# A change to a kernel

A Trainium2 kernel in Tile for eight cores. Each change is traced through the code before it is run; then its result is given, and at the end why.

## The inputs

From the reference program:

~~~python
D_MODEL = 1024
BATCH = 1
SEQ = 1024
DEPTH = 1
D_PLE = 256
RET_HEAD_DIM = 128
RET_WIDTH = D_MODEL // 2
RET_HEADS = RET_WIDTH // RET_HEAD_DIM
RET_CHUNK = 128
RWKV_HEAD_DIM = 64
RWKV_WIDTH = D_MODEL - RET_WIDTH
RWKV_HEADS = RWKV_WIDTH // RWKV_HEAD_DIM
DECAY_LORA = 64
AAA_LORA = 64
GATE_LORA = 128
D_FF = ((8 * D_MODEL + 3 * 256 - 1) // (3 * 256)) * 256
RET_COLS = 4 * RET_WIDTH
RWKV_COLS = 3 * RWKV_WIDTH + DECAY_LORA + AAA_LORA + GATE_LORA
IN_COLS = RET_COLS + RWKV_COLS
NORM_EPS = 1e-6
RET_GN_EPS = 1e-5
RWKV_GN_EPS = 64e-5
kernel_name = "hybrid_retention_rwkv7_parallel_heads"
_first_inputs = setup_float32
_narrow_inputs = setup_float32
~~~

The reference program's inputs, by name, type and shape, before any split over the cores:

~~~text
x: bfloat16 [1, 1024, 1024]
p: bfloat16 [1, 1, 1024, 256]
norm_mix_w: bfloat16 [1, 1024]
w_in: bfloat16 [1, 1024, 3840]
ret_norm_w: bfloat16 [1, 512]
rw_mu: bfloat16 [1, 1792]
rw_w0: bfloat16 [1, 512]
rw_w2: bfloat16 [1, 64, 512]
rw_a0: bfloat16 [1, 512]
rw_a2: bfloat16 [1, 64, 512]
rw_g2: bfloat16 [1, 128, 512]
rw_k_k: bfloat16 [1, 512]
rw_k_a: bfloat16 [1, 512]
rw_r_k: bfloat16 [1, 8, 64]
rw_ln_w: bfloat16 [1, 512]
rw_ln_b: bfloat16 [1, 512]
w_o: bfloat16 [1, 1024, 1024]
norm_ffn_w: bfloat16 [1, 1024]
w_gate: bfloat16 [1, 1024, 2816]
w_up: bfloat16 [1, 1024, 2816]
w_down: bfloat16 [1, 2816, 1024]
norm_ple_w: bfloat16 [1, 1024]
w_ple_gate: bfloat16 [1, 1024, 1024]
w_ple_up: bfloat16 [1, 256, 1024]
final_norm_w: bfloat16 [1024]
~~~

## The kernel

This version passes the check below. Parts that the changes do not touch are left out, as marked.

~~~python
from contextlib import ExitStack
import numpy as np
import ml_dtypes
import concourse.bass as bass
from concourse import mybir
from concourse.libnrt import PhysicalAddress
from concourse.replica_groups import get_dma_mask_from_physical, logical_to_physical_core_id
BF = mybir.dt.bfloat16
F32 = mybir.dt.float32
ALU = mybir.AluOpType
ACT = mybir.ActivationFunctionType
ALL8 = ("core_a", "core_b", "hbm")
GROUPS = [list(range(8))]
LC = 0.5 * float(np.exp(-0.5))
# ... lines 15 to 28 left out
def _constants():
    bf = ml_dtypes.bfloat16
    i = np.arange(128)
    ident = np.eye(128, dtype=np.float32)
# ... lines 33 to 35 left out
    lt = (i[:, None] < i[None, :]).astype(np.float32)
    le = (i[:, None] <= i[None, :]).astype(np.float32)
# ... lines 38 to 43 left out
    idc = np.concatenate([ident[:64, :64], ident[:64, :64]], axis=0)
# ... lines 45 to 60 left out
def kernel(tc, ins, outs):
    nc = tc.nc
    out = outs[0]
    V, S, G, PE, SP = nc.vector, nc.scalar, nc.gpsimd, nc.tensor, nc.sync
    pid = nc.partition_id()
# ... lines 66 to 70 left out
    def mm(o, l, r, start=True, stop=True, skip=False):
        return PE.matmul(o, lhsT=l, rhs=r, start=start, stop=stop, skip_group_check=skip)
# ... lines 73 to 86 left out
    with wpool as wp, pool as kp, ExitStack() as wu_stack, tc.psum_pool(name="ps1", bufs=1) as pp:
# ... lines 88 to 94 left out
        vecf = kp.tile([128, 40], F32, name="vecf")
# ... lines 96 to 100 left out
        eps = kp.tile([128, 4], F32, name="eps")
        fnw = kp.tile([128, 1024], BF, name="fnw")
        ident = pack[:, 0:128]
        rotm = pack[:, 128:256]
        lt = pack[:, 256:384]
        le = pack[:, 384:512]
# ... lines 107 to 110 left out
        idc = pack[:, 834:898]
# ... lines 112 to 115 left out
        with tc.sbuf_pool(name="p1", bufs=1) as p1, ExitStack() as pm_stack:
            pm = pm_stack.enter_context(tc.sbuf_pool(name="pm", bufs=1, side="right"))
# ... lines 118 to 133 left out
            rnw = p1.tile([128, 512], BF, name="rnw")
# ... lines 135 to 191 left out
            wur = ins["w_up"][0].rearrange("(k p) f -> p k f", p=128)
            def wload(dst, src, kn=4, window=2, lo=0, hi=2816):
                for f0 in range(lo, hi, 512):
                    fn = min(512, 2816 - f0)
                    for k in range(0, 8, kn):
                        wdma(dst[:, k : k + kn, f0 : f0 + fn], src[:, k : k + kn, f0 : f0 + fn], window)
            wload(wg, wgr, 4, 3)
            wdma(fnw[:], ins["final_norm_w"].rearrange("(o d) -> o d", o=1).partition_broadcast(128))
            if True:
                def bank(n, b, dt=F32, w=512):
                    return pp.tile([128, w], dt, name=n, tag=f"b{b}", bufs=1)
                class Two:
                    def __init__(self, n, b):
                        self.t = [bank(f"{n}_{h}", b + h) for h in range(2)]
                    def __getitem__(self, idx):
                        p, f = idx
                        h = f.start // 512
                        return self.t[h][p, f.start - 512 * h : f.stop - 512 * h]
                ALLP = slice(0, 128)
                xnA = pm.tile([128, 9, 8, 128], BF, name="xnA")
# ... lines 212 to 238 left out
                with tc.collective(replica_groups=GROUPS, shared_outs=[xnA[:, 1:9], lrA[:, 1:9]], sems=3) as cc:
                    inc0 = cc.remote_dma_broadcast_einops(xnA[:, 1:9, 0:4], xnO[:, 0:4], remote_sem=cc.sems[0], repeat="R p k t -> S p R k t")
                    inc1 = cc.remote_dma_broadcast_einops(lrA[:, 1:9], lrO[:], remote_sem=cc.sems[1], repeat="R p t -> S p R t")
                    inc2 = cc.remote_dma_broadcast_einops(xnA[:, 1:9, 4:8], xnO[:, 4:8], remote_sem=cc.sems[2], repeat="R p k t -> S p R k t")
                    cc.wait_inc(cc.sems[0], inc0, acquire=[xnA[:, 1:9, 0:4]])
                    cc.wait_inc(cc.sems[1], inc1, acquire=[lrA[:, 1:9]])
                    cc.wait_inc(cc.sems[2], inc2, acquire=[xnA[:, 1:9, 4:8]])
                gw = p1.tile([128, 512], BF, name="gw")
                gth = p1.tile([128, 512], BF, name="gth", tag="s_kn", bufs=1)
# ... lines 248 to 250 left out
                S.activation(gth[:], psg[:], ACT.Tanh, scale=0.5)
                S.copy(gw[:], psg[:])
                G.tensor_scalar(gth[:], gth[:], 0.5, 0.5, op0=ALU.mult, op1=ALU.add)
                G.tensor_tensor(gw[:], gw[:], gth[:], op=ALU.mult)
                pva = bank("pva", 3, BF, 40)
                PE.transpose(pva[:, 0:6], va[:], ident[0:6, 0:6])
                om = p1.tile([128, 10], F32, name="om")
                V.tensor_scalar(om[:, 1:3], pva[:, 0:2], -1.0, 1.0, op0=ALU.mult, op1=ALU.add)
                V.tensor_copy(vecf[:, 1:3], pva[:, 0:2])
                V.tensor_scalar(om[:, 4:6], pva[:, 2:4], 0.5, None, op0=ALU.mult)
# ... lines 261 to 267 stand in the diff
                    V.tensor_copy(vecf[:, 3:4], pvr[:, 0:1])
                    V.tensor_copy(vecf[:, 7:9], pvr[:, 1:3])
                    V.tensor_scalar(om[:, 3:4], vecf[:, 3:4], -1.0, 1.0, op0=ALU.mult, op1=ALU.add)
# ... lines 271 to 276 stand in the diff
                    for _ in range(min(n, len(queue))):
                        queue.pop(0)()
                def proj_one(dst, w, h, k):
                    mm(
                        dst[:].rearrange("p (r t) -> p r t", r=4),
                        w[:, k, 0:128],
                        xnA[:, 1 + 4 * h : 5 + 4 * h, k, :],
# ... lines 284 to 289 left out
                def wt(n):
                    return p1.tile([128, 512], BF, name=n, tag="s_" + n, bufs=1)
                def c64(n, tag, bufs=2):
                    return p1.tile([128, 8, 64], BF, name=n, tag=tag, bufs=bufs)
                def flat(t):
                    return t[:].rearrange("p c t -> p (c t)")
                def f32(n):
                    return p1.tile([128, 512], F32, name=n, tag="f", bufs=6)
                def s1(n):
# ... lines 299 to 308 stand in the diff
                k_ = p1.tile([128, 512], BF, name="k_")
                vtok = p1.tile([128, 8, 128], BF, name="vtok")
                Wa = p1.tile([128, 8, 128], BF, name="Wa")
                gd = p1.tile([128, 128], F32, name="gd")
                gdb = p1.tile([128, 128], BF, name="gdb")
                n2 = p1.tile([128, 2, 4], F32, name="n2")
# ... lines 315 to 320 stand in the diff
                def q_proj(nm, w, b, k):
                    if k == 0:
                        psqk[nm] = bank("ps" + nm, b)
                    mm(
                        psqk[nm][:].rearrange("p (r t) -> p r t", r=4),
                        w[:, k, 0:128],
                        xnA[:, bass.ds(1 + 4 * (pid % 2), 4), k, :],
# ... lines 328 to 330 left out
                    if k == 7:
                        raw[nm] = pm.tile([128, 512], BF, name="raw" + nm)
                        S.copy(raw[nm][:], psqk[nm][:])
                def products(nm, E):
                    rc = pm.tile([128, 512], BF, name="rc" + nm)
                    rs2 = pm.tile([128, 512], BF, name="rs" + nm)
                    E.tensor_tensor(rc[:], raw[nm][:], trig[:, 0:512], op=ALU.mult)
                    E.tensor_tensor(rs2[:], raw[nm][:], trig[:, 512:1024], op=ALU.mult)
                    rot[nm] = (rc, rs2)
                mine = p1.tile([128, 2, 512], BF, name="mine")
                rr = p1.tile([128, 2, 2, 512], BF, name="rr")
                def rope(n, nm, sc, b):
                    rc, rs2 = rot[nm]
                    pr = bank("pr" + nm, b)
                    mm(pr[:], ident, rc[:], stop=False)
                    mm(pr[:], rotm, rs2[:], start=False)
                    S.activation(mine[:, n, :], pr[:], ACT.Copy, scale=sc)
                def chunk(n, c):
                    return rr[:, c // 4, n, (c % 4) * 128 : (c % 4) * 128 + 128]
                def swap_halves():
                    with tc.collective(replica_groups=GROUPS, shared_outs=[rr[:]], sems=1, alternate_barrier_sems=True) as cc:
                        for arm in tc.SwitchCoreId([mybir.EngineType.Pool]):
                            rank = arm.logical % 8
                            total = 0
                            for other in (rank ^ 1, rank):
                                phys = logical_to_physical_core_id(arm.logical - rank + other, arm.node_id_4)
                                pa = PhysicalAddress.from_phys(phys)
                                cc.remote_dma(
                                    rr[:, rank % 2],
                                    mine[:],
                                    remote_sem=cc.sems[0],
                                    pid=pa.pnc,
                                    routing_id=pa.rid,
                                    dma_engine_mask=get_dma_mask_from_physical(arm.pa.phys, phys),
# ... lines 365 to 375 stand in the diff
                        mm(psd[:, 1:129], w5g[:, k, :], xnO[:, k, :], start=(k == 0), stop=(k == 7))
                    for k in range(8):
                        mm(psd[:, 0:1], w5g[:, k, :], prevc[:, k : k + 1], start=(k == 0), stop=(k == 7))
                    S.activation(gd[:], psd[:, 1:129], ACT.Copy, scale=om[:, 2:3])
                    return psd
                def gd_finish(psd):
                    V.scalar_tensor_tensor(gd[:], psd[:, 0:128], vecf[:, 2:3], gd[:], op0=ALU.mult, op1=ALU.add)
                    S.activation(gd[:], gd[:], ACT.Tanh, scale=0.5)
                    V.tensor_scalar(gdb[:], gd[:], 0.5, 0.5, op0=ALU.mult, op1=ALU.add)
                mats = {}
                def masked(nm, lh, rh, mask, b, halves=(0, 1)):
                    if nm not in mats:
                        mats[nm] = p1.tile([128, 8, 128], BF, name=nm + "T", tag="m_" + nm, bufs=1)
                    dst = mats[nm]
                    for g in halves:
                        psm = bank(f"psm{nm}{g}", b + g)
                        for c in range(4 * g, 4 * g + 4):
                            H, t0 = where(c)
                            T = slice(t0, t0 + 128)
# ... lines 395 to 401 stand in the diff
                            G.tensor_tensor(dst[:, G4], dst[:, G4], mb, op=ALU.mult)
                def low_block(X21):
# ... lines 404 to 413 stand in the diff
                        PE.transpose(pta[:, j * 128 : (j + 1) * 128], at[:, j * 128 : (j + 1) * 128], ident)
                    V.tensor_tensor(
                        Wa[:, :, 0:64].rearrange("p (g j) f -> p g j f", g=2),
                        pta[:].rearrange("p (j g f) -> p g j f", j=4, g=2),
                        n2[:].unsqueeze(3).broadcast_to([128, 2, 4, 64]),
                        op=ALU.mult,
                    )
                def w_values():
# ... lines 422 to 428 stand in the diff
                        PE.transpose(ptt[:, j * 128 : (j + 1) * 128], src[:, j * 128 : (j + 1) * 128], ident)
                    tk = p1.tile([128, 4, 128], BF, name=nm)
                    S.copy(tk[:].rearrange("p j f -> p (j f)"), ptt[:])
                    mats[nm] = tk
                def where(c):
                    g, j = divmod(c, 4)
                    return slice(64 * g, 64 * g + 64), j * 128
                def block_mm(dst, lh, rh, start=True):
                    for c in range(8):
                        for b in range(2):
                            B = slice(64 * b, 64 * b + 64)
                            mm(dst[B, c * 64 : c * 64 + 64], lh[B, c, :], rh[B, c, :], start=start, skip=not start)
# ... lines 441 to 443 left out
                def shift5(h):
                    C = slice(h * 512, (h + 1) * 512)
                    V.tensor_scalar(t5[:, C], lrf[:, 128 + 512 * h : 640 + 512 * h], om[:, 1:2], None, op0=ALU.mult)
                    V.tensor_scalar(h5[:, C], lrf[:, 127 + 512 * h : 639 + 512 * h], vecf[:, 1:2], None, op0=ALU.mult)
                    V.tensor_tensor(h5[:, C], h5[:, C], t5[:, C], op=ALU.add)
                    S.activation(h5[0:64, C], h5[0:64, C], ACT.Tanh)
                def scale4(s, h):
                    P, H = slice(64 * s, 64 * s + 64), slice(64 * h, 64 * h + 64)
                    S.activation(t4[s][H, :], ps4[h][P, :], ACT.Copy, scale=om[P, 0:1])
                def shift4(s, h):
                    P, H = slice(64 * s, 64 * s + 64), slice(64 * h, 64 * h + 64)
                    hh = (r_, k_)[s]
                    if h == 0:
                        V.tensor_copy(hh[H, 0:1], t4[s][H, 0:1])
                    else:
                        V.scalar_tensor_tensor(hh[H, 0:1], ps4[0][P, 511:512], vecf[P, 0:1], t4[s][H, 0:1], op0=ALU.mult, op1=ALU.add)
                    V.scalar_tensor_tensor(hh[H, 1:512], ps4[h][P, 0:511], vecf[P, 0:1], t4[s][H, 1:512], op0=ALU.mult, op1=ALU.add)
                def lora(h):
                    H = slice(64 * h, 64 * h + 64)
                    mm(psz[H, :], wa2[0:64, :], h5[0:64, h * 512 : (h + 1) * 512])
                    mm(psa[H, :], wa2[64:128, :], h5[64:128, h * 512 : (h + 1) * 512])
                shift5(0)
                shift5(1)
                psz = bank("psz", 4)
                psa = bank("psa", 5)
                for h in range(2):
# ... lines 470 to 514 stand in the diff
                V.tensor_scalar(n2[:], pn[:, 0:8].rearrange("p (j h) -> p h j", h=2), 1e-24, None, op0=ALU.max)
                V.reciprocal(n2[:], n2[:])
                n2c = n2[:].rearrange("p h j -> p (h j)")
                n2b = n2c.unsqueeze(2).broadcast_to([128, 8, 64])
                V.tensor_tensor(M2[:], gtc.unsqueeze(1).broadcast_to([128, 8, 64]), n2b, op=ALU.mult)
                P2 = slice(64, 128)
                X = c64("x0", "X")
                psx = [bank(f"psx{g}", 4 + g) for g in range(2)]
                for g in range(2):
                    for c in range(4 * g, 4 * g + 4):
                        H, t0 = where(c)
                        for b in range(2):
                            T = slice(t0 + 64 * b, t0 + 64 * b + 64)
                            mm(psx[g][64 * b : 64 * b + 64, (c % 4) * 64 : (c % 4) * 64 + 64], at[H, T], bt[H, T])
# ... lines 529 to 535 stand in the diff
                        B = slice(64 * b, 64 * b + 64)
# ... lines 537 to 549 stand in the diff
                V.tensor_tensor(TT[:], XT[:], idc.unsqueeze(1).broadcast_to([128, 8, 64]), op=ALU.add)
                fil(3)
                psX, psXT = bank("psX", 2), bank("psXT", 3)
                psT = bank("psT", 4)
                for lev in range(1, 6):
                    block_mm(psX, XT, X)
                    Xn = c64(f"x{lev}", "X")
                    V.tensor_copy(flat(Xn), psX[:])
                    if lev < 5:
                        block_mm(psXT, X, XT)
# ... lines 560 to 598 stand in the diff
                rktok = p1.tile([128, 8, 128], BF, name="rktok")
                Rf = p1.tile([128, 8, 64], F32, name="Rf", tag="f", bufs=6)
                Rb = p1.tile([128, 8, 64], BF, name="Rb", tag="s_Gp", bufs=1)
                sm = p1.tile([128, 8, 128], BF, name="sm")
                def ret_tokens(b):
                    pk = bank("pk", b, BF, 1024)
                    for c in range(8):
                        PE.transpose(pk[:, c * 128 : (c + 1) * 128], chunk(0, c), ident)
                    S.activation(flat(rktok), pk[:], ACT.Copy, scale=rcol[:, 0:1])
                def ret_update():
                    psU = bank("psU", 4)
                    for c in range(7):
                        mm(psU[:, c * 64 : (c + 1) * 64], rktok[:, c, :], vtok[:, c, 0:64])
                    return psU
                def ret_state(c):
                    if c == 0:
                        V.tensor_copy(Rf[:, 1, :], psU[:, 0:64])
                    else:
                        V.scalar_tensor_tensor(Rf[:, c + 1, :], Rf[:, c, :], rcol[:, 2:3], psU[:, c * 64 : (c + 1) * 64], op0=ALU.mult, op1=ALU.add)
                def ret_scores(g):
                    pss[g] = bank(f"pss{g}", g)
                    for j in range(4):
                        mm(pss[g][:, j * 128 : (j + 1) * 128], chunk(0, 4 * g + j), chunk(1, 4 * g + j))
                def ret_mask(g):
                    G4 = slice(4 * g, 4 * g + 4)
                    mb = rmask[:].unsqueeze(1).broadcast_to([128, 4, 128])
                    if g == 0:
                        V.tensor_tensor(sm[:, G4], pss[g][:].rearrange("p (c t) -> p c t", c=4), mb, op=ALU.mult)
                    else:
                        S.copy(sm[:, G4].rearrange("p c t -> p (c t)"), pss[g][:])
                        G.tensor_tensor(sm[:, G4], sm[:, G4], mb, op=ALU.mult)
                pss = {}
                def ret_out():
                    psR = bank("psR", 6)
                    for c in range(8):
                        O = slice(c * 64, (c + 1) * 64)
# ... lines 635 to 643 left out
                def rwkv_gate():
                    psg2 = bank("psg2", 4)
                    mm(psg2[:], gdb[:], g2[:])
                    S.copy(gsb[:], psg2[:])
                psu = {}
                def ple_in():
                    ptp = bank("ptp", 4, BF, 256)
                    for k in range(2):
                        PE.transpose(ptp[:, k * 128 : (k + 1) * 128], po[:, k * 128 : (k + 1) * 128], ident)
                    S.copy(pT[:], ptp[:])
# ... lines 654 to 658 left out
                def ple_out():
                    for h in range(2):
                        S.activation(up[:, h * 512 : h * 512 + 512], psu[h][:], ACT.Copy, scale=0.5)
                W = Wa
                R2 = p1.tile([128, 8, 128], BF, name="R2", tag="m_ak", bufs=1)
                L1, L2 = slice(0, 64), slice(64, 128)
                pw = Two("pw", 2)
# ... lines 666 to 675 stand in the diff
                V.tensor_copy(ph[0:64, 9:10], cmid[64:128, 0:1])
# ... lines 677 to 707 stand in the diff
                ysb = p1.tile([128, 8, 64], BF, name="ysb", tag="s_am", bufs=1)
                rs = p1.tile([128, 8], F32, name="rs")
                nb = p1.tile([128, 8], F32, name="nb")
                bv = p1.tile([128, 8, 64], BF, name="bv", tag="s_ta", bufs=1)
                sb = p1.tile([128, 2, 4], F32, name="sb")
                psM = bank("psM", 5)
                for c in range(8):
                    g, j = divmod(c, 4)
                    mm(psM[0:64, c * 64 : (c + 1) * 64], W[:, c, 0:64], btok[:, j, 64 * g : 64 * g + 64], stop=False)
                    mm(psM[0:64, c * 64 : (c + 1) * 64], sel0, sel0, start=False)
                V.tensor_copy(MT[:].rearrange("p c f -> p (c f)"), psM[0:64, :])
                psS = bank("psS", 2)
                psY = {}
                def ys(c):
                    return psY[c // 4][:, (c % 4) * 64 : (c % 4) * 64 + 64]
                for c in range(8):
                    g, j = divmod(c, 4)
# ... lines 725 to 731 stand in the diff
                    for c in range(4 * g, 4 * g + 4):
                        mm(psH[L1, c * 128 : (c + 1) * 128], W[:, c, 0:64], rbT[:, c, :], start=False, skip=True)
                    S.copy(HT[:, 4 * g : 4 * g + 4, :].rearrange("p j t -> p (j t)"), psH.t[g][0:64, :])
                def stats(c):
                    bs = p1.tile([128, 6], F32, name=f"bs{c}", tag="bs", bufs=4)
                    V.bn_stats(bs[:], ys(c))
                    V.bn_aggr(mv[:, c, :], bs[:])
                def scales(g):
                    Q = slice(4 * g, 4 * g + 4)
                    V.tensor_scalar(nb[:, Q], mv[:, Q, 1], 64e-5, None, op0=ALU.add)
                    G.tensor_tensor(rs[:, Q], nb[:, Q], mhalf[:, 0:4], op=ALU.pow)
                ymid = p1.tile([128, 4, 64], F32, name="ymid")
                def normalise_first():
                    Q = slice(0, 4)
                    V.scalar_tensor_tensor(nb[:, Q], mv[:, Q, 0], -1.0, rs[:, Q], op0=ALU.mult, op1=ALU.mult)
                    for c in range(4):
                        S.activation(ysb[:, c, :], ys(c), ACT.Identity, scale=rs[:, c : c + 1], bias=nb[:, c : c + 1])
                def affine_first():
                    V.tensor_tensor(ysb[:, 0:4], ysb[:, 0:4], lnw[:].unsqueeze(1).broadcast_to([128, 4, 64]), op=ALU.mult)
                    V.tensor_tensor(ysb[:, 0:4], ysb[:, 0:4], bv[:, 0:4], op=ALU.add)
                def centre(c):
                    V.scalar_tensor_tensor(ymid[:, c - 4, :], ys(c), mv[:, c, 0:1], lnw[:], op0=ALU.subtract, op1=ALU.mult)
                def rescale(c):
                    V.scalar_tensor_tensor(ysb[:, c, :], ymid[:, c - 4, :], rs[:, c : c + 1], bv[:, c, :], op0=ALU.mult, op1=ALU.add)
                states = {}
                def step(c):
                    O = slice(c * 64, (c + 1) * 64)
                    Sc = p1.tile([64, 64], BF, name=f"S{c}", tag="Sc", bufs=7)
                    V.tensor_scalar(Sc[:], psS[0:64, (c - 1) * 64 : c * 64], ph[0:64, c - 1 : c], None, op0=ALU.mult)
                    if c < 7:
                        mm(psS[0:64, O], MT[:, c, :], Sc[:], start=False, skip=True)
                    states[c] = Sc
                def y_own(c):
                    mm(ys(c), rbT[:, c, :], W[:, c, 64:128], start=(c % 4 == 0), skip=True)
                    mm(ys(c), rkT[:, c, :], vtok[:, c, 64:128], start=False, skip=True)
# ... lines 767 to 808 stand in the diff
                    stats(c)
                scales(1)
                normalise_first()
                psd = gd_gate()
                pvn = bank("pvn", 3, BF, 40)
                PE.transpose(pvn[:, 0:19], vr[:], ident[0:19, 0:19])
# ... lines 815 to 824 left out
                S.copy(vecf[:, 24:40], pvn[:, 3:19])
# ... lines 826 to 828 left out
                for f in range(8):
                    mm(pxs(f), xo[:, f * 128 : (f + 1) * 128], ident, start=(f % 4 == 0), skip=True)
                yw = p1.tile([128, 8, 64], BF, name="yw", tag="s_m_", bufs=1)
# ... lines 832 to 866 left out
        with tc.sbuf_pool(name="p2", bufs=1, reuse_waits="tile") as p2:
# ... lines 868 to 887 left out
                s = p2.tile([128, 8, 128], BF, name=name + "sq", tag="sq", bufs=1)
# ... lines 889 to 905 left out
            for f0 in range(0, 22, 4):
# ... lines 907 to 913 left out
                rb = rF[:].unsqueeze(1).broadcast_to([128, nb, 128])
# ... lines 915 to 958 left out
            for z, (c0, n, _) in enumerate(cols):
                C = slice(c0, c0 + n)
# ... lines 961 to 968 left out
            for h in range(2):
                C = slice(512 * h, 512 * h + 512)
# ... lines 971 to 977 left out
            with tc.collective(replica_groups=GROUPS, shared_outs=[wo[:]], sems=4) as cc:
                for arm in tc.SwitchCoreId([mybir.EngineType.Pool]):
# ... lines 980 to 982 left out
                    if rank:
                        mask = get_dma_mask_from_physical(arm.pa.phys, root)
                        for z, C in enumerate(pieces):
                            cc.remote_dma(wv[:, rank, C], yo[:, C], remote_sem=cc.sems[z], pid=rpa.pnc, routing_id=rpa.rid, dma_engine_mask=mask)
                    else:
# ... lines 988 to 992 left out
                        for z, C in enumerate(pieces):
                            cc.wait_inc(cc.sems[z], total, acquire=[wv[:, 1:8, C]])
# ... lines 995 to 997 left out
~~~

## The check

Each version is built for the chip and then run in the instruction-level simulator with its race detector on. The run must end, and the outputs must be finite and agree with the reference within bounds. A version can fail by a data race, a semaphore race, a deadlock, NaN or inf, wrong values, a read of memory that it has not written, or a refusal by the build. The simulator fills memory that was never written with NaN and refuses most reads of bytes that still belong to an earlier tile. Tile gives a tile its slot at its first write; tiles of one tag take their slots in the order in which the code first writes them, while other ready work may be reordered; a deadlock over slots is found when the kernel is built. The race detector takes semaphore waits and drains, with what follows from them, as order. Queue order serves between TensorE's matmuls and transposes, except in the row-tile case below; on another engine it does not order a compute instruction's write after an earlier compute instruction's read, whatever the distance. It also counts as data races, when nothing orders them, two engines on one PSUM bank and 32-partition quadrant, reads included; two matmuls from different row tiles of one tiling mode into one bank and quadrant; and two Pool instructions in which different Q7 cores both read or both write the same 16 partitions, the cores being counted from each operand's start partition. A wait on an engine's compute instruction covers its earlier compute instructions. Most reads of SBUF or PSUM bytes last written under another tensor's name are refused, padding included.

## Change 1, to the kernel above

~~~diff
--- before.py
+++ after.py
@@ -261,7 +261,9 @@
                 V.tensor_scalar(om[:, 0:1], pva[:, 4:5], -1.0, 1.0, op0=ALU.mult, op1=ALU.add)
                 V.tensor_copy(vecf[:, 0:1], pva[:, 4:5])
                 V.tensor_scalar(om[:, 6:7], pva[:, 5:6], -1.0, None, op0=ALU.mult)
+                V.tensor_scalar(om[:, 9:10], pva[:, 5:6], 0.5, None, op0=ALU.mult)
                 rkw = p1.tile([128, 2], BF, name="rkw")
+                dg = [p1.tile([128, 128], BF, name=f"dg{i}") for i in range(2)]
                 def columns():
                     pvr = bank("pvr", 1, BF, 40)
                     PE.transpose(pvr[:, 0:3], vr[0:3, :], ident[0:3, 0:3])
@@ -271,6 +273,10 @@
                     V.tensor_scalar(om[:, 7:8], vecf[:, 7:8], 0.5, None, op0=ALU.mult)
                     V.tensor_scalar(om[:, 8:9], vecf[:, 7:8], -0.5, 1.0, op0=ALU.mult, op1=ALU.add)
                     V.tensor_scalar(rkw[:], half, vecf[:, 8:9], None, op0=ALU.mult)
+                    V.memset(om[0:64, 3:4], 1.0)
+                    V.memset(vecf[0:64, 3:4], 0.0)
+                    V.tensor_scalar(dg[0][:], ident, om[:, 3:4], None, op0=ALU.mult)
+                    V.tensor_scalar(dg[1][:], ident, vecf[:, 3:4], None, op0=ALU.mult)
                 prevc = p1.tile([128, 8], BF, name="prevc")
                 queue = []
                 def fil(n):
@@ -299,10 +305,9 @@
                     return p1.tile([128, 512], BF, name=n, tag="s_" + n, bufs=1)
                 t5 = pm.tile([128, 1024], BF, name="t5", tag="e2", bufs=4)
                 h5 = pm.tile([128, 1024], BF, name="h5", tag="e2", bufs=4)
-                t3 = pm.tile([128, 1024], BF, name="t3", tag="t3", bufs=1)
-                vsh = pm.tile([128, 1024], BF, name="vsh", tag="e2", bufs=4)
-                vT = pm.tile([128, 1024], BF, name="vT", tag="e2", bufs=4)
-                kn, sq, at, am, bt, m_, kt, rt, rkk = (wt(n) for n in ("kn", "sq", "at", "am", "bt", "m_", "kt", "rt", "rkk"))
+                vraw = pm.tile([128, 1026], BF, name="vraw")
+                sq, at, am, bt, m_, kt, rt, rkk = (wt(n) for n in ("sq", "at", "am", "bt", "m_", "kt", "rt", "rkk"))
+                XT12 = c64("XT12", "XT12", 1)
                 k2 = m_
                 ta, Gp, Gi, Gf = (s1(n) for n in ("ta", "Gp", "Gi", "Gf"))
                 r_ = p1.tile([128, 512], BF, name="r_")
@@ -315,6 +320,7 @@
                 M2 = p1.tile([128, 8, 64], BF, name="M2")
                 onesf = p1.tile([128, 1], F32, name="onesf")
                 V.memset(onesf[:], 1.0)
+                V.memset(vraw[:, 0:2], 0.0)
                 rot = {}
                 psqk = {}
                 raw = {}
@@ -365,11 +371,13 @@
                                 )
                                 total += bin(get_dma_mask_from_physical(phys, arm.pa.phys)).count("1")
                             cc.wait_inc(cc.sems[0], total, acquire=[rr[:]])
-                def v_tok():
-                    pv = bank("pv", 5, BF, 1024)
-                    for c in range(8):
-                        PE.transpose(pv[:, c * 128 : (c + 1) * 128], vT[:, c * 128 : (c + 1) * 128], ident)
-                    S.copy(flat(vtok), pv[:])
+                def v_tok(g):
+                    pv = bank(f"pv{g}", 6 + g)
+                    for c in range(4 * g, 4 * g + 4):
+                        O = slice((c % 4) * 128, (c % 4) * 128 + 128)
+                        mm(pv[:, O], vraw[:, 2 + c * 128 : 130 + c * 128], dg[0][:], stop=False)
+                        mm(pv[:, O], vraw[:, 1 + c * 128 : 129 + c * 128], dg[1][:], start=False)
+                    S.copy(vtok[:, 4 * g : 4 * g + 4, :].rearrange("p c t -> p (c t)"), pv[:])
                 def gd_gate():
                     psd = bank("psd", 7, F32, 132)
                     for k in range(8):
@@ -395,7 +403,7 @@
                             mm(psm[:, (c % 4) * 128 : (c % 4) * 128 + 128], lh[H, T], rh[H, T])
                         G4 = slice(4 * g, 4 * g + 4)
                         mb = mask.unsqueeze(1).broadcast_to([128, 4, 128])
-                        if nm != "rb":
+                        if nm == "rk" or nm == "ak":
                             V.tensor_tensor(dst[:, G4], psm[:].rearrange("p (c t) -> p c t", c=4), mb, op=ALU.mult)
                         else:
                             S.copy(dst[:, G4].rearrange("p c t -> p (c t)"), psm[:])
@@ -404,10 +412,7 @@
                     p21 = bank("p21", 5, BF)
                     for c in range(8):
                         PE.transpose(p21[0:64, c * 64 : c * 64 + 64], X21[P2, c, :], ident[P2, P2])
-                    XT12 = c64("XT12", "XT12", 1)
-                    G.tensor_copy(XT12[P2], idc[P2].unsqueeze(1).broadcast_to([64, 8, 64]))
                     S.copy(XT12[0:64].rearrange("p c t -> p (c t)"), p21[0:64, :])
-                    mats["XT12"] = XT12
                 def w_keys():
                     pta = bank("pta", 5, BF)
                     for j in range(4):
@@ -422,7 +427,9 @@
                     psq = bank("psq0", 5)
                     for c in range(8):
                         mm(psq[:, c * 64 : (c + 1) * 64], mats["ak"][:, c, :], vtok[:, c, 64:128])
-                    V.tensor_tensor(Wa[:, :, 64:128], psq[:].rearrange("p (c f) -> p c f", c=8), n2b, op=ALU.mult)
+                    for g in range(2):
+                        G4 = slice(4 * g, 4 * g + 4)
+                        V.tensor_tensor(Wa[:, G4, 64:128], psq[:, 256 * g : 256 * g + 256].rearrange("p (c f) -> p c f", c=4), n2b[:, G4], op=ALU.mult)
                 def tokens(nm, src, b):
                     ptt = bank("pt" + nm, b, BF)
                     for j in range(4):
@@ -470,45 +477,44 @@
                     proj(ps4[h], w4, h, range(4))
                 lora(0)
                 lora(1)
+                columns()
                 for h in range(2):
                     proj(ps4[h], w4, h, range(4, 8))
                 thz = f32("thz")
                 S.activation(thz[:], psz[:], ACT.Tanh, scale=0.5, bias=om[:, 4:5])
                 S.activation(ta[:], psa[:], ACT.Tanh, scale=0.5, bias=om[:, 5:6])
-                G.tensor_scalar(am[:], ta[:], -0.5, -0.5, op0=ALU.mult, op1=ALU.add)
-                gcum, gc, ngp = f32("gcum"), f32("gc"), f32("ngp")
+                S.activation(Gp[:], thz[:], ACT.Exp, scale=LC, bias=eps[:, 3:4])
+                G.tensor_scalar(Gp[:], Gp[:], om[:, 6:7], None, op0=ALU.mult)
+                G.tensor_scalar(am[:], ta[:], om[:, 9:10], om[:, 9:10], op0=ALU.mult, op1=ALU.add)
+                G.tensor_scalar(m_[:], ta[:], om[:, 7:8], om[:, 8:9], op0=ALU.mult, op1=ALU.add)
+                gcum, gc = f32("gcum"), f32("gc")
                 gv = gcum[:].rearrange("p (j t) -> p j t", j=4)
                 cmid = p1.tile([128, 5], F32, name="cmid")
                 V.tensor_tensor_scan(gcum[:], thz[:], onesf[:].broadcast_to([128, 512]), 0.0, op0=ALU.add, op1=ALU.add)
                 V.tensor_copy(cmid[:, 0:4].unsqueeze(2), gv[:, :, 63:64])
                 V.tensor_tensor(gc[:].rearrange("p (j t) -> p j t", j=4), gv, cmid[:, 0:4].unsqueeze(2).broadcast_to([128, 4, 128]), op=ALU.subtract)
-                G.tensor_tensor(ngp[:], thz[:], gc[:], op=ALU.subtract)
                 scale4(1, 0)
                 shift4(1, 0)
                 scale4(1, 1)
                 S.activation(Gi[:], gc[:], ACT.Exp, scale=LC)
+                G.tensor_tensor(am[:], am[:], Gi[:], op=ALU.mult)
                 shift4(1, 1)
-                S.activation(Gp[:], ngp[:], ACT.Exp, scale=LC, bias=eps[:, 3:4])
+                S.activation(Gf[:], gc[:], ACT.Exp, scale=-LC)
                 S.activation(sq[:], k_[:], ACT.Square, scale=om[:, 6:7])
-                V.tensor_tensor(am[:], am[:], Gi[:], op=ALU.mult)
-                V.tensor_scalar(kn[:], k_[:], om[:, 6:7], None, op0=ALU.mult)
-                V.tensor_tensor(bt[:], kn[:], am[:], op=ALU.mult)
-                V.tensor_tensor(at[:], kn[:], Gp[:], op=ALU.mult)
+                V.tensor_tensor(Gp[:], Gp[:], Gf[:], op=ALU.mult)
+                V.tensor_tensor(at[:], k_[:], Gp[:], op=ALU.mult)
+                V.tensor_tensor(bt[:], k_[:], am[:], op=ALU.mult)
                 scale4(0, 0)
                 scale4(0, 1)
-                S.activation(Gf[:], gc[:], ACT.Exp, scale=-LC)
                 ps3 = [bank(f"ps3{h}", 6 + h) for h in range(2)]
                 for h in range(2):
                     proj(ps3[h], w3, h)
-                columns()
-                G.tensor_scalar(m_[:], ta[:], om[:, 7:8], om[:, 8:9], op0=ALU.mult, op1=ALU.add)
                 G.tensor_tensor(k2[:], k_[:], m_[:], op=ALU.mult)
                 G.tensor_tensor(kt[:], k2[:], Gi[:], op=ALU.mult)
-                G.tensor_tensor(gw[:], gw[:], rnw[:], op=ALU.mult)
+                G.tensor_copy(XT12[64:128], idc[64:128].unsqueeze(1).broadcast_to([64, 8, 64]))
                 k_items = [lambda k=k: q_proj("k", wk, 0, k) for h in range(1) for k in range(8)]
                 q_items = [lambda k=k: q_proj("q", wq, 1, k) for h in range(1) for k in range(8)]
                 queue += k_items + q_items
-                fil(3)
                 pn = bank("pn", 1, F32, 16)
                 for j in range(4):
                     mm(pn[:, 2 * j : 2 * j + 2], sq[:, j * 128 : (j + 1) * 128], half)
@@ -529,7 +535,9 @@
                 for g in range(2):
                     G4 = slice(4 * g, 4 * g + 4)
                     V.tensor_tensor(X[:, G4], psx[g][:, 0:256].rearrange("p (c t) -> p c t", c=4), M2[:, G4], op=ALU.mult)
-                fil(8)
+                for h in range(2):
+                    S.copy(vraw[:, 2 + h * 512 : 514 + h * 512], ps3[h][:])
+                fil(3)
                 pxt = bank("pxt", 5, BF)
                 for c in range(8):
                     for b in range(2):
@@ -537,13 +545,6 @@
                         PE.transpose(pxt[B, c * 64 : c * 64 + 64], X[B, c, :], ident[B, B])
                 XT = c64("xt0", "XT")
                 S.copy(flat(XT), pxt[:])
-                for h in range(2):
-                    C = slice(h * 512, h * 512 + 512)
-                    S.activation(t3[64:128, C], ps3[h][64:128, :], ACT.Copy, scale=om[64:128, 3:4])
-                    S.activation(vsh[64:128, C], ps3[h][64:128, :], ACT.Copy, scale=vecf[64:128, 3:4])
-                    S.copy(vT[0:64, C], ps3[h][0:64, :])
-                G.tensor_copy(vT[64:128, 0:1], t3[64:128, 0:1])
-                G.tensor_tensor(vT[64:128, 1:1024], vsh[64:128, 0:1023], t3[64:128, 1:1024], op=ALU.add)
                 shift4(0, 0)
                 shift4(0, 1)
                 TT = c64("tt0", "TT")
@@ -560,39 +561,41 @@
                         XTn = c64(f"xt{lev}", "XT")
                         S.copy(flat(XTn), psXT[:])
                         XT = XTn
+                    if lev == 1:
+                        mm(psT[:], ident, flat(TT), skip=True)
+                    else:
+                        block_mm(psT, X, TT, start=False)
+                        TT = c64(f"tt{lev - 1}", "TT")
+                        S.copy(flat(TT), psT[:])
                     X = Xn
                     if lev == 1:
-                        mm(psT[:], ident, flat(TT), skip=True)
-                        fil(len(queue))
+                        fil(2)
+                        products("k", G)
+                        G.tensor_tensor(rt[:], r_[:], Gf[:], op=ALU.mult)
+                        G.tensor_tensor(rkk[:], r_[:], k2[:], op=ALU.mult)
+                        G.tensor_tensor(gw[:], gw[:], rnw[:], op=ALU.mult)
+                    elif lev == 2:
                         w_keys()
-                        products("k", V)
-                    elif lev == 2:
-                        tokens("bk", bt, 5)
-                        rope(0, "k", 128.0**-0.5, 0)
-                        products("q", V)
+                        masked("ak", kt, at, lt, 6)
                     elif lev == 3:
-                        masked("ak", kt, at, lt, 6)
-                        rope(1, "q", 1.0, 1)
-                        v_tok()
-                        swap_halves()
-                    elif lev == 4:
+                        v_tok(0)
                         X21 = c64("X21", "X21", 1)
-                        ps21 = [bank(f"ps21{g}", 6 + g, F32, 256) for g in range(2)]
+                        ps21 = bank("ps21", 0)
                         for c in range(8):
                             H, t0 = where(c)
-                            mm(ps21[c // 4][P2, (c % 4) * 64 : (c % 4) * 64 + 64], at[H, t0 + 64 : t0 + 128], bt[H, t0 : t0 + 64])
-                        for g in range(2):
-                            G4 = slice(4 * g, 4 * g + 4)
-                            V.tensor_tensor(X21[P2, G4], ps21[g][P2, :].rearrange("p (c t) -> p c t", c=4), n2b[P2, G4], op=ALU.mult)
-                        V.tensor_tensor(rt[:], r_[:], Gf[:], op=ALU.mult)
-                        G.tensor_tensor(rkk[:], r_[:], k2[:], op=ALU.mult)
+                            mm(ps21[P2, c * 64 : c * 64 + 64], at[H, t0 + 64 : t0 + 128], bt[H, t0 : t0 + 64])
+                    elif lev == 4:
+                        v_tok(1)
+                        V.tensor_tensor(X21[P2], ps21[P2, :].rearrange("p (c t) -> p c t", c=8), n2b[P2], op=ALU.mult)
+                    else:
+                        fil(1)
                         w_values()
-                    else:
-                        low_block(X21)
-                        masked("rb", bt, rt, le, 6)
-                    block_mm(psT, X, TT, start=False)
-                    TT = c64(f"tt{lev}", "TT")
-                    (V.tensor_copy if lev % 2 else S.copy)(flat(TT), psT[:])
+                block_mm(psT, X, TT, start=False)
+                TT = c64("tt5", "TT")
+                S.copy(flat(TT), psT[:])
+                low_block(X21)
+                rope(0, "k", 128.0**-0.5, 0)
+                fil(2)
                 wu_box = []
                 yra = p1.tile([128, 8, 64], BF, name="yra")
                 yr = p1.tile([128, 8, 64], BF, name="yr", tag="s_Gi", bufs=1)
@@ -666,10 +669,32 @@
                 def split_copy(dst, src, P):
                     V.tensor_copy(dst[P, 0:4, :].rearrange("p c f -> p (c f)"), src[P, 0:512])
                     S.copy(dst[P, 4:8, :].rearrange("p c f -> p (c f)"), src[P, 512:1024])
-                XT12, btok, rbT = mats["XT12"], mats["bk"], mats["rb"]
                 for c in range(8):
                     mm(pw[L1, c * 128 : (c + 1) * 128], TT[L1, c, :], W[L1, c, :])
                 split_copy(W, pw, L1)
+                fil(3)
+                pw2 = Two("pw2", 4)
+                for c in range(8):
+                    mm(pw2[L2, c * 128 : (c + 1) * 128], XT12[:, c, :], W[:, c, :])
+                split_copy(R2, pw2, L2)
+                fil(8)
+                tokens("bk", bt, 6)
+                tokens("kk", kt, 7)
+                btok, ktok = mats["bk"], mats["kk"]
+                products("q", V)
+                for c in range(8):
+                    mm(pw[L2, c * 128 : (c + 1) * 128], TT[L2, c, :], R2[L2, c, :])
+                split_copy(W, pw, L2)
+                rope(1, "q", 1.0, 1)
+                swap_halves()
+                masked("rb", bt, rt, le, 6)
+                rbT = mats["rb"]
+                V.tensor_copy(prevc[:].unsqueeze(1), xnA[:, bass.ds(pid, 1), :, 127])
+                pm_stack.close()
+                wup = wu_stack.enter_context(tc.sbuf_pool(name="wupool", bufs=1, side="right", reuse_waits="tile"))
+                wu = wup.tile([128, 8, 2816], BF, name="wu")
+                wload(wu, wur, 2, 3, 0, 1536)
+                wu_box.append(wu)
                 ph = p1.tile([64, 12], F32, name="ph")
                 V.tensor_tensor(ph[0:64, 0:3], cmid[0:64, 1:4], cmid[0:64, 0:3], op=ALU.subtract)
                 V.tensor_tensor(ph[0:64, 8:9], gcum[0:64, 511:512], cmid[0:64, 3:4], op=ALU.subtract)
@@ -677,31 +702,6 @@
                 V.tensor_tensor(ph[0:64, 3:4], ph[0:64, 8:9], ph[0:64, 9:10], op=ALU.add)
                 V.tensor_tensor(ph[0:64, 4:7], cmid[64:128, 1:4], cmid[64:128, 0:3], op=ALU.subtract)
                 S.activation(ph[0:64, 0:7], ph[0:64, 0:7], ACT.Exp, scale=-LC)
-                masked("rk", kt, rt, le, 0, (0,))
-                ret_tokens(6)
-                pw2 = Two("pw2", 4)
-                for c in range(8):
-                    mm(pw2[L2, c * 128 : (c + 1) * 128], XT12[:, c, :], W[:, c, :])
-                split_copy(R2, pw2, L2)
-                masked("rk", kt, rt, le, 0, (1,))
-                rkT = mats["rk"]
-                tokens("kk", kt, 7)
-                ktok = mats["kk"]
-                ret_scores(0)
-                for c in range(8):
-                    mm(pw[L2, c * 128 : (c + 1) * 128], TT[L2, c, :], R2[L2, c, :])
-                split_copy(W, pw, L2)
-                V.tensor_copy(prevc[:].unsqueeze(1), xnA[:, bass.ds(pid, 1), :, 127])
-                ret_scores(1)
-                ret_mask(1)
-                pm_stack.close()
-                wup = wu_stack.enter_context(tc.sbuf_pool(name="wupool", bufs=1, side="right", reuse_waits="tile"))
-                wu = wup.tile([128, 8, 2816], BF, name="wu")
-                wload(wu, wur, 2, 3, 0, 1536)
-                wu_box.append(wu)
-                pn2 = bank("pn2", 7, F32, 16)
-                for j in range(4):
-                    mm(pn2[:, 2 * j : 2 * j + 2], rkk[:, j * 128 : (j + 1) * 128], rkw[:])
                 HT = p1.tile([64, 8, 128], BF, name="HT")
                 MT = p1.tile([64, 8, 64], BF, name="MT", tag="s_Gf", bufs=1)
                 mv = p1.tile([128, 8, 2], F32, name="mv")
@@ -725,7 +725,8 @@
                     O = slice(c * 64, (c + 1) * 64)
                     mm(psS[0:64, O], btok[:, j, 64 * g : 64 * g + 64], W[:, c, 64:128], start=(c == 0), skip=True)
                     mm(psS[0:64, O], ktok[:, j, 64 * g : 64 * g + 64], vtok[:, c, 64:128], start=False, skip=True)
-                psU = ret_update()
+                masked("rk", kt, rt, le, 0)
+                rkT = mats["rk"]
                 psH = Two("psH", 6)
                 def h_out(g):
                     mm(psH.t[g][0:64, :], sel1 if g else sel0, rt[:], skip=True)
@@ -767,42 +768,50 @@
                 def y_state(c):
                     mm(ys(c), HT[:, c, :], states[c][:], start=False, skip=True)
                 step(1)
-                ret_mask(0)
+                pn2 = bank("pn2", 4, F32, 16)
+                for j in range(4):
+                    mm(pn2[:, 2 * j : 2 * j + 2], rkk[:, j * 128 : (j + 1) * 128], rkw[:])
+                step(2)
                 h_out(0)
                 V.tensor_copy(sb[:], pn2[:, 0:8].rearrange("p (j h) -> p h j", h=2))
+                step(3)
+                h_out(1)
+                ret_tokens(4)
+                ret_scores(0)
+                step(4)
+                ret_scores(1)
+                psY[0], psY[1] = bank("psY0", 3), bank("psY1", 5)
+                ret_mask(0)
+                ret_mask(1)
                 G.tensor_tensor(bv[:], vtok[:, :, 64:128], sb[:].rearrange("p h j -> p (h j)").unsqueeze(2).broadcast_to([128, 8, 64]), op=ALU.mult)
                 G.tensor_tensor(bv[:], bv[:], lnb[:].unsqueeze(1).broadcast_to([128, 8, 64]), op=ALU.add)
-                ret_state(0)
-                ret_state(1)
-                step(2)
-                h_out(1)
-                ret_state(2)
-                ret_state(3)
-                step(3)
-                psY[0], psY[1] = bank("psY0", 3), bank("psY1", 5)
                 for c in range(0, 4):
                     y_own(c)
-                ret_state(4)
-                ret_state(5)
-                step(4)
-                for c in range(4, 8):
-                    y_own(c)
-                ret_state(6)
-                S.copy(Rb[:, 1:8, :], Rf[:, 1:8, :])
+                psU = ret_update()
                 step(5)
                 for c in range(1, 4):
                     y_state(c)
+                for c in range(4, 8):
+                    y_own(c)
+                ret_state(0)
                 stats(0)
+                ret_state(1)
                 stats(1)
+                ret_state(2)
                 step(6)
                 y_state(4)
                 y_state(5)
+                ret_state(3)
                 stats(2)
+                ret_state(4)
                 stats(3)
+                ret_state(5)
                 scales(0)
                 step(7)
+                ret_state(6)
                 y_state(6)
                 y_state(7)
+                S.copy(Rb[:, 1:8, :], Rf[:, 1:8, :])
                 ret_out()
                 ret_exchange()
                 for c in range(4, 8):
~~~

### Trace

1. The diff, hunk by hunk.
   - `om[:, 9:10]` and tiles `dg[0]`, `dg[1]` are added.
   - `columns()` sets rows 0:64 of `om` and `vecf` column 3, then writes `dg`.
   - `t3`, `vsh`, `vT` and `kn` go. `vraw` (1026 bf16) and an early `XT12` come, and `vraw[:, 0:2]` is zeroed.
   - `v_tok(g)` becomes matmuls into banks 6 and 7.
   - `masked` uses VectorE only for rk and ak.
   - `low_block` loses its Pool copy. `w_values` splits its product in two.
   - `columns()` moves up. Decay and key products are regrouped, and `ngp` goes.
   - Fill counts change: 3, 3, 2, 1, 2, 3, 8.
   - The level loop delays `psT` by one level. `ps21` becomes one tile in bank 0.
   - The tail reorders the tokens, ropes, swap, masks, `psH`, `psY`, `psU` and state steps.

2. Columns and constants. `om` has 10 columns, so 9:10 is inside it. `om[:, 3:4]` is computed as 1 - vecf before the two memsets on rows 0:64, and `dg` reads both afterwards on the same engine. Tile supplies those waits. Does the earlier `columns()` meet a live tile in bank 1? At its old place `ps4` was still awaited by `shift4(0, ...)`, so `ps4` cannot sit in tag b1 without blocking the passing code. `psz` and `psa` are 4 and 5. It closes. `m_` reads `om[:, 7:9]`, now written before it in program order.

3. Decay algebra. Old bt = (k·om6)(-0.5ta-0.5)Gi with om6 = -a, so it is k·a(0.5ta+0.5)Gi. New am = ta·om9+om9 with om9 = 0.5a, times Gi, times k: equal. Old Gp = exp(LC(thz-gc)+e), multiplied by k·om6. New Gp = exp(LC·thz+e)·om6·exp(-LC·gc), multiplied by k: equal apart from rounding. `Gf` is written before that product reads it.

4. `v_tok`. The output at [t, f] is the sum over p of vraw[p, 2+t]·dg0[p, f] plus vraw[p, 1+t]·dg1[p, f].
   - For c=0 the second operand is columns 1:129, and column 1 is the memset zero. For c=7 it is 897:1025, and the first operand is 898:1026, the last column of the tile. For c=4 they start at 514 and 513, across both copies.
   - Rows 0:64 have dg0=1 and dg1=0, which is the old plain copy. Rows 64:128 give the old shift.
   - Does a later `start` in the bank hurt an earlier group? The Trainium skill's PSUM page says that the first matmul of a group clears bits, not data, and each pair is finished before the next begins. No sum is lost.

5. Fillers. Sixteen items. After `vraw`: k0-2. The unchanged `fil(3)`: k3-5. Level 1: k6-7, so `raw["k"]` exists before `products("k", G)`. Level 5: q0; then q1-2, q3-5, q6-7, all before `products("q", V)`. Bank 0 runs psk, `ps21`, `prk`; bank 1 runs pn, psq, `prq`. Each has its reader before the next first write.

6. Level loop. Level 1 seeds `psT` with TT0. Level 2 adds X1·TT0 before `X = Xn`, and level 5 adds X4·TT3 to give TT4. After the loop X5·TT4 gives tt5. That is five updates, as before. `X` has two slots, and X(lev-2) was last read one level earlier. It closes.

7. `ps21`. The new code is `ps21 = bank("ps21", 0)` with `mm(ps21[P2, c * 64 : c * 64 + 64], at[H, t0 + 64 : t0 + 128], bt[H, t0 : t0 + 64])`. Which array rows does each matmul use?
   - `where(c)`: c=0 gives H = 0:64, t0 = 0. c=3 gives H = 0:64, t0 = 384. c=4 gives H = 64:128, t0 = 0. c=7 gives H = 64:128, t0 = 384.
   - The stationary operand is 64 partitions by 64 columns, so the row tile is 0 for c=0..3 and 64 for c=4..7, in one tiling mode.
   - The output is always partitions 64:128, quadrants 2 and 3, of bank 0: columns 0:256, then 256:512.
   - So c=3 and c=4 come from different row tiles into one bank and the same quadrants. The old code wrote `ps21[c // 4]`, banks 6 and 7, one bank for each row tile.

8. Does anything order c=3 before c=4? They are consecutive TensorE instructions of one unrolled loop, with no read of `ps21` between them and disjoint columns. The only reader, `V.tensor_tensor(X21[P2], ps21[P2, :]...)`, stands at level 4. Between these two TensorE instructions only queue order exists, and the check does not accept it across row tiles of one tiling mode in one bank and quadrant. The Trainium skill's PSUM page gives the hardware ground: row tiles may not access one PSUM bank at the same time, disjoint columns collide too, and software must synchronise. No printed line does so.

9. The same test elsewhere. `psx[g]` and `masked` keep one bank per g. `block_mm` and `pxt` write row tile B to partitions B, so the quadrants differ. `lora` sends its two row tiles to `psz` and `psa`. `pw` and `pw2` use one row set per bank and quadrant at a time, with copies between. `v_tok` contracts all 128 rows. Only `ps21` merges two row tiles.

10. The tail. `tokens` bk and kk take banks 6 and 7 after `v_tok` and ak; rb then takes both, then `psH`. Bank 4 runs `pw2`, `pn2`, `pk`, `psU`, each read before the next. `psM` in bank 5 is copied before `psY1`. `rkT` precedes `y_own`, `swap_halves` precedes `ret_tokens`, and `pm_stack.close()` follows the last `raw`, `rot` and `vraw` use. `XT12[64:128]` is written by Pool and 0:64 in `low_block`, both before `pw2`.

11. Weighing. The algebra, fill counts, bank reuse and delayed `psT` all close. The `ps21` merge does not: matmuls c=0..3 and c=4..7 share bank 0, quadrants 2 and 3, from row tiles 0 and 64, ordered by the queue alone. This holds on every schedule, since no semaphore separates them. The forecast is a data race reported as a PSUM conflict between two TensorE writes.

Verdict before the run: it fails with a data race (chance of passing: 5 in 100).

### Result

The version failed with a data race.

~~~text
concourse.bass_interp.WorkerRaceCondition: Worker process crashed during simulation: 1 (exit code 1), 2 (exit code 1), 3 (exit code 1), 4 (exit code 1), 5 (exit code 1), 6 (exit code 1), 7 (exit code 1), 8 (exit code 1)
Worker 1 raised bass_rust.PsumBankConflict: PSUM bank conflict (core 0): PE WRITE(ps21_658) and the earlier PE WRITE(ps21_658) both use PSUM bank 1, partitions 64-95, and nothing orders them: the earlier instruction is PE instruction #520 and engine PE is only synchronized with PE instructions through #392. PSUM collision: two Tensor Engine matmuls from different row tiles (stationary operands at SBUF partitions 0 and 64, tiling mode 64x64) write the same PSUM bank quadrant (partitions 64-127 and 64-127) without ordering. The PE array runs different row tiles of one tiling mode concurrently; o [cut]
Prior Instruction I-662 :  PE Matmult out=[dt.float32@ps21_658_set+32960:[[512, 64], [1, 64]]] in=[dt.bfloat16@bt_288_set+384:[[512, 64], [1, 64]], dt.bfloat16@at_286_set+448:[[512, 64], [1, 64]]] start_tensor_calc=True stop_tensor_calc=True tile_size=(64, 64) tile_position=(0, 64) ldweights=False  layer=timed_kernel
Current Instruction I-663 :  PE Matmult out=[dt.float32@ps21_658_set+33024:[[512, 64], [1, 64]]] in=[dt.bfloat16@bt_288_set+32768:[[512, 64], [1, 64]], dt.bfloat16@at_286_set+32832:[[512, 64], [1, 64]]] start_tensor_calc=True stop_tensor_calc=True tile_size=(64, 64) tile_position=(64, 64) ldweights=False  layer=timed_kernel
Prior Instruction Traceback:
File "kernel.py", line 586, in kernel
mm(ps21[P2, c * 64 : c * 64 + 64], at[H, t0 + 64 : t0 + 128], bt[H, t0 : t0 + 64])
File "kernel.py", line 72, in mm
return PE.matmul(o, lhsT=l, rhs=r, start=start, stop=stop, skip_group_check=skip)
~~~

## Trying a fix

Steps 7 and 8 found it. I-662 is c=3 (output offset 32960, row tile 0) and I-663 is c=4 (33024, row tile 64). Both write `ps21_658`; PE #520 is beyond the synchronized #392. The message is cut after "concurrently; o". One bank per row tile cures it.

~~~diff
--- before.py
+++ after.py
@@ -581,11 +581,13 @@
                         v_tok(0)
                         X21 = c64("X21", "X21", 1)
-                        ps21 = bank("ps21", 0)
+                        ps21 = [bank(f"ps21{g}", g, F32, 256) for g in range(2)]
                         for c in range(8):
                             H, t0 = where(c)
-                            mm(ps21[P2, c * 64 : c * 64 + 64], at[H, t0 + 64 : t0 + 128], bt[H, t0 : t0 + 64])
+                            mm(ps21[c // 4][P2, (c % 4) * 64 : (c % 4) * 64 + 64], at[H, t0 + 64 : t0 + 128], bt[H, t0 : t0 + 64])
                     elif lev == 4:
                         v_tok(1)
-                        V.tensor_tensor(X21[P2], ps21[P2, :].rearrange("p (c t) -> p c t", c=8), n2b[P2], op=ALU.mult)
+                        for g in range(2):
+                            G4 = slice(4 * g, 4 * g + 4)
+                            V.tensor_tensor(X21[P2, G4], ps21[g][P2, :].rearrange("p (c t) -> p c t", c=4), n2b[P2, G4], op=ALU.mult)
                     else:
                         fil(1)
~~~

Tags b0 and b1 now each hold one row tile. Bank tag b1 is free there: `pn` was read for `n2`, and `psq` is first written by `fil(1)` at level 5, after the level 4 products read both halves. The columns of `at`, `bt` and `X21` and the scaling by `n2b` are unchanged, and no SBUF is added. The remaining risk is a fault in the heavily reordered tail, which the first run never reached. Chance of passing: 77 in 100.

The patched version passed the check.

The run confirms that one bank per row tile ends the conflict and that the check finds no second fault behind it; the patched version was not run on a chip. The patch cures the fault and adds no wait between the two halves. It gives up the merged tile and the single VectorE product, and takes bank tag `b1` for levels 3 and 4. The printed matmuls show no other place to mend.

## Why change 1 failed

Queue order serves between TensorE's matmuls and transposes except across row tiles of one tiling mode that write one bank and quadrant; the check's rules say so. Before the change, `ps21[c // 4]` gave each row tile its own bank, so no order between them was needed.

A chip would be harmed (not run): the Trainium skill's PSUM page reports error 1004 for two row tiles in one bank and quadrant at 4 or more fp32 columns; each matmul here has 64.

The trace in hindsight. Steps 7 and 8 decided it.

Step 4 is loose: "they start at 514 and 513, across both copies". The copies fill 2:514 and 514:1026, so only the operand 513:641 straddles them; 514:642 lies in the second copy alone.

Step 2 only infers where `ps4` sits, since the lines that allocate it are left out. Step 9's word "Only" can cover printed matmuls alone.

The patched version, which differs only in this block, settles the doubts on the fill counts, the delayed `psT`, `v_tok` and the tail's bank reuse as far as the simulator goes.

To carry over. When a change merges per-half PSUM tiles into one, check the start partition of each matmul's stationary operand: two row tiles of one tiling mode that write one bank and quadrant need separate banks, separate quadrants, or a wait or an explicit drain between them, even with disjoint columns on one TensorE queue.
